# A change to a kernel

A Trainium2 kernel in raw Bass. Each change is traced through the code before it is run; then its result is given, and at the end why.

## The inputs

From the reference program:

~~~python
D_MODEL = 1024
BATCH = 1
SEQ = 512
DEPTH = 2
DEC_BATCH = 8
DEC_SEQ = 16
PAST_LEN = 256
CHUNK = 64
Q_BLOCK = 128
EPS = 1e-6
FOX_HEADS = 6
FOX_DIM = 64
FOX_W = FOX_HEADS * FOX_DIM
DSA_HEADS = 4
DSA_DIM = 64
DSA_W = DSA_HEADS * DSA_DIM
IDX_HEADS = 8
IDX_DIM = 32
TOPK_MAX = 256
MLA_HEADS = 6
MLA_Q_LORA = 256
MLA_KV_LORA = 128
MLA_NOPE = 64
MLA_ROPE = 32
MLA_V = 64
MLA_W = MLA_HEADS * MLA_V
ROPE_THETA = 10000.0
REL_BUCKETS = 32
REL_MAX_DIST = 128
D_FF = -(-8 * D_MODEL // (3 * 256)) * 256
IN_SPLITS = (FOX_W, FOX_W, FOX_W, FOX_HEADS,
             DSA_W, DSA_DIM, DSA_DIM, IDX_HEADS * IDX_DIM, IDX_DIM, IDX_HEADS,
             MLA_Q_LORA, MLA_KV_LORA, MLA_ROPE)
D_IN = sum(IN_SPLITS)
kernel_name = 'hybrid_streaming_encoder_step'
~~~

The reference program's inputs, by name, type and shape:

~~~text
x_prompt: float32 [1, 512, 1024]
x_sample: float32 [8, 16, 1024]
cache_fox_k: float32 [2, 8, 256, 6, 64]
cache_fox_v: float32 [2, 8, 256, 6, 64]
cache_fox_logf: float32 [2, 8, 256, 6]
cache_dsa_k: float32 [2, 8, 256, 64]
cache_dsa_v: float32 [2, 8, 256, 64]
cache_idx_k: float32 [2, 8, 256, 32]
cache_mla_ckv: float32 [2, 8, 256, 128]
cache_mla_kpe: float32 [2, 8, 256, 32]
rel_bias: float32 [32, 4]
norm_mix: float32 [2, 1024]
w_in: float32 [2, 1024, 2254]
fox_gq: float32 [2, 64]
fox_gk: float32 [2, 64]
fox_bf: float32 [2, 6]
dsa_gq: float32 [2, 64]
dsa_gk: float32 [2, 64]
idx_gk: float32 [2, 32]
mla_gqa: float32 [2, 256]
mla_wqb: float32 [2, 256, 576]
mla_gqn: float32 [2, 64]
mla_gqr: float32 [2, 32]
mla_gkv: float32 [2, 128]
mla_gkr: float32 [2, 32]
mla_wkvb: float32 [2, 128, 768]
mla_gkn: float32 [2, 64]
w_fox_out: float32 [2, 384, 1024]
w_dsa_out: float32 [2, 256, 1024]
w_mla_out: float32 [2, 384, 1024]
w_gate: float32 [2, 1024, 3072]
w_o: float32 [2, 1024, 1024]
norm_ffn: float32 [2, 1024]
w_ffn_in: float32 [2, 1024, 5632]
w_ffn_out: float32 [2, 2816, 1024]
~~~

## The kernel

This version passes the check below. Parts that the changes do not touch are left out, as marked.

~~~python
from contextlib import ExitStack
import concourse.bass as bass
from concourse import mybir
F32 = mybir.dt.float32
F32R = mybir.dt.float32r
BF16 = mybir.dt.bfloat16
ALU = mybir.AluOpType
ACT = mybir.ActivationFunctionType
AX = mybir.AxisListType
P = 128
D, DEPTH, SEQ, DECB, DECT, PAST = 1024, 2, 512, 8, 16, 256
FH, DH, MH, IH = 6, 4, 6, 8
HD, IDM, ROPE = 64, 32, 32
QL, KVL = 256, 128
DFF = 2816
TT = (SEQ + DECB * DECT) // P
PT_TILES = SEQ // P
NTOK = TT * P
HALF = NTOK // 2
KD = D // P
# ... lines 21 to 27 left out
GROUPS = [(1158, 384), (1542, 296), (0, 384), (384, 384), (768, 390), (1838, 416)]
FF_GROUPS = [8, 8, 6]
C_IN = 0
C_GATE = C_IN + 4 * len(GROUPS)
# ... lines 32 to 68 left out
for _n, _w in (("ident", P), ("ones", P), ("tri", P), ("btri", P), ("suffix", P), ("fchunk", P), ("fdec", P), ("delta", DECT), ("bsel", DECB), ("cos", TT * ROPE),
# ... lines 70 to 75 left out
for _n, _w in (("eye", P), ("causal", P), ("chunk", P), ("mfox", 240), ("mall", 240), ("rsel", DECB * HD), ("gsel", FH * P), ("fsel", 4 * FH * DECT)):
# ... lines 77 to 88 left out
DSA_ITEMS = [("dsa", h, t) for t in range(PT_TILES) for h in range(DH)] + [("dsas", None, b) for b in range(DECB)]
# ... lines 90 to 148 left out
HOME = {
# ... lines 150 to 155 left out
    "gnorm": 40960, "g1": 40960, "ff_act": 45056, "act": 47616, "kf": 47616, "g3": 48640, "rope_new": 52224,
    "qzm": 52736, "wz": 53760, "ktb0": 53760, "rope_past1": 55040, "ctb1": 57088, "g6": 56320, "p_d": 57856, "mv": 60032, "g7": 64000,
# ... lines 158 to 173 left out
    def __init__(self, sem, per_layer=0, credit=0):
        self.sem, self.per_layer, self.credit = sem, per_layer, credit
    def at(self, layer, n):
        return layer * self.per_layer + (self.credit + n)
def build_program(nc, io):
    ctx = ExitStack()
    with ctx:
        def sig(name, per_layer=0, credit=0):
            return Signal(ctx.enter_context(nc.semaphore(name)), per_layer, credit)
# ... lines 183 to 187 left out
        def place(name, shape, off, dt=F32):
            return nc.alloc_sbuf_tensor_at(name, shape, dt, offset=off)
# ... lines 190 to 201 left out
        def home(name, shape, dt=F32, of=None, off=0):
            at = r_pool + HOME[of or name] + off
            width = 2 if dt == BF16 else 4
            for n in shape[1:]:
                width *= n
            assert at + width <= nc.sbuf_usable_end, name
            return place(name, shape, at, dt)
# ... lines 209 to 223 left out
        gcol = place("gcol", [P, 5], r_gc)
        pen_streams = place("pen_streams", [P, PAST + P], r_pen, BF16)
        ssq = place("ssq", [P, RSLOT, 18], r_ss)
        rsq = place("rsq", [P, RSLOT, 18], r_rs)
        mx = place("mx", [P, 6, 4], r_sm)
        mhalf = place("mhalf", [P, 18], r_sm + 96)
        lnss = place("lnss", [P, 8], r_sm + 192)
        lnr = place("lnr", [P, 8], r_sm + 224)
        w8 = place("w8", [P, DECB], r_w8)
        top8 = place("top8", [P, 8], r_w8 + 32)
        x_sb = home("x_sb", [P, TT, D])
        xn = home("xn", [P, 2, D])
        gnorm = home("gnorm", [P, D])
# ... lines 237 to 242 stand in the diff
        ff_act = home("ff_act", [P, NTOK])
        raw += [home(f"raw{k}", [P, 1024], F32, "rx", 4096 * (k - 2)) for k in (2, 3)]
        h_full = [home(f"h_full{k}", [P, 4, NTOK], F32, "act", KD * NTOK * 4 * k + 4 * NTOK * 4) for k in range(2)]
        th_hi = home("th_hi", [P, 4, 4, HALF], F32R, "th")
        th_lo = home("th_lo", [P, 4, 4, HALF], F32R, "th", 16 * HALF * 4)
        w_sums = home("w_sums", [P, SUMS, 512], F32, "sums")
        part = home("part", [P, 3, HALF], F32, "ub")
        op_hi = [home(f"op_hi{k}", [P, 512], F32R, "sx", 4096 * k) for k in range(3)]
        op_lo = [home(f"op_lo{k}", [P, 512], F32R, "sx", 4096 * k + 2048) for k in range(3)]
        for k in range(2):
            for n, w in ((0, r_w + 8192), (1, r_w + 16384)):
                op_hi.append(place(f"op_hi{3 + 2 * k + n}", [P, 512], w + 4096 * k, F32R))
                op_lo.append(place(f"op_lo{3 + 2 * k + n}", [P, 512], w + 4096 * k + 2048, F32R))
# ... lines 256 to 258 left out
        p_d = home("p_d", [P, TT, 384])
# ... lines 260 to 321 left out
        bias = home("bias", [P, DH, 512])
        biasd = home("biasd", [DH * DECT, 384])
        zd = home("zd", [P, 2, DH * DECT])
# ... lines 325 to 331 left out
            return masks[0:rows, at + a:at + (w if b is None else b)]
        def gn(name):
            at, w = GAIN[name]
            return gains[:, at:at + w]
        def pen_of(t, a, b):
            return pen[:, PEN_AT[t] + a:PEN_AT[t] + b]
        ps = ctx.enter_context(nc.psum_tensor("ps", [P, 8, 512], F32))
        ident = cst("ident")
        STORED = 16 * TT
        chunk_landed = [sig(f"chunk_landed{k}", 16 * LANDED_IN_ALL[k]) for k in range(4)]
        hi_made, lo_made, w_used = sig("hi_made", MADE_IN_ALL), sig("lo_made", MADE_IN_ALL, 2), sig("w_used", MADE_IN_ALL, 2)
        h_copied, h_summed, t_made, th_made, th_split = sig("h_copied", 4), sig("h_summed", 2), sig("t_made", 4), sig("th_made", 4), sig("th_split", 4)
        first_out = sig("first_out", len(FAST))
        sums_made, part_made, silu_half = sig("sums_made", SUMS * len(FAST)), sig("part_made", 5 * len(FAST)), sig("silu_half", len(FAST))
# ... lines 346 to 351 stand in the diff
        ln_sum, ln_root, ln_xn = (sig(n, 2 * TT) for n in ("ln_sum", "ln_root", "ln_xn"))
        ln_tr, ln_hi, ln_lo = (sig(n, 4 * TT) for n in ("ln_tr", "ln_hi", "ln_lo"))
        row_groups = len(GROUPS) + 2 + 2 * len(FF_GROUPS)
        tile_done, proj_out = sig("tile_done", row_groups * (TT - 1)), sig("proj_out", len(GROUPS) * TT)
        x_added = sig("x_added", (2 + 2 * len(FF_GROUPS)) * TT, TT)
        y_done, mix_ready, y_used = sig("y_done", 2 * KD), sig("mix_ready", KD), sig("y_used", 3 * KD)
        g_done, g_moved, g_out = (sig("g_done", GATE_HALVES // 2), sig("g_moved", GATE_HALVES),
                                  [sig(f"g_out{k}", 16 * 3 * GATE_KEPT) for k in range(2)])
        g_in, g_ready, acc_made, mix_half = sig("g_in", 16 * GATE_KEPT), sig("g_ready", KD), sig("acc_made", KD), sig("mix_half", KD)
        at_hi, at_lo, vd_made = sig("at_hi", 1), sig("at_lo", 3), sig("vd_made", 1)
        plain_made, plain_high = sig("plain_made", FF_PLAIN), sig("plain_high", FF_PLAIN)
        silu_ready, act_ready = sig("silu_ready", DFF // P, 2), sig("act_ready", DFF // P, 2)
        sq_sum, sq_root = (sig(n, len(ROOT_WIDTHS)) for n in ("sq_sum", "sq_root"))
        it_scores, it_max, it_exp, it_sum, it_tr, it_pt, it_pv, it_out = (
# ... lines 366 to 381 left out
        pen_ready, bias_in = sig("pen_ready", PT_TILES), sig("bias_in", 16 * 3 * DH)
        store_fox, store_mla, store_dsa = sig("store_fox", 3 * STORED), sig("store_mla", 2 * STORED), sig("store_dsa", 3 * STORED)
        dve_tick, pe_tick, pool_tick, sp_tick = (sig(n) for n in ("dve_tick", "pe_tick", "pool_tick", "sp_tick"))
        def rows_bcast(ap, n):
            return bass.AP(tensor=ap.tensor, offset=ap.offset, ap=[list(ap.ap[0]), [0, n]] + [list(x) for x in ap.ap[1:]])
        def cols_bcast(ap, n):
            return bass.AP(tensor=ap.tensor, offset=ap.offset, ap=[list(x) for x in ap.ap] + [[0, n]])
        def stepped(ap, step, n):
            return bass.AP(tensor=ap.tensor, offset=ap.offset, ap=[list(ap.ap[0]), [step, n], list(ap.ap[-1])])
        def item_shape(i):
            kind, h, t = ALL_ITEMS[i]
            rows = {"foxs": 96, "mlas": 96, "dsas": DH * DECT}.get(kind, P)
# ... lines 394 to 397 left out
        def own_heads(at, b, src, pairs):
            cols = slice(SEQ + DECT * b, SEQ + DECT * b + DECT)
            return [(at[HD * e:HD * e + HD, 0:pairs, cols], stepped(src[HD * e:HD * e + HD, DECT * e:DECT * e + DECT], 2 * DECT, pairs))
                    for e in range(2)]
        SCALE = {"fox": HD ** -0.5, "mla": MD ** -0.5, "dsa": HD ** -0.5}
        y_rows = [io["y_prompt"].rearrange("b (t p) d -> (b t) p d", p=P)[t, :, :] for t in range(PT_TILES)]
        y_rows.append(io["y_sample"].rearrange("b s d -> (b s) d"))
        x_rows = [io["x_prompt"].rearrange("b (t p) d -> (b t) p d", p=P)[t, :, :] for t in range(PT_TILES)]
        x_rows.append(io["x_sample"].rearrange("b s d -> (b s) d"))
        def out_rows(name, layer, t):
            if t < PT_TILES:
                a = io["p_" + name]
                return a[layer, 0, t * P:(t + 1) * P]
# ... lines 411 to 417 stand in the diff
        gate_first = lambda c: raw[raw_slot(c)][:, 0:512]
        gate_second = lambda c: raw[raw_slot(c)][:, 512:1024]
        up_first = lambda c: raw[raw_slot(c + 1)][:, 0:512]
        up_second = lambda c: raw[raw_slot(c + 1)][:, 512:1024]
        T_AT = ((0, 0, 0), (1, 0, HALF), (2, 1, HALF), (3, 1, 0))
        T_COPIED = 3
        FIRST_PARTS = (slice(0, 2 * P), slice(2 * P, NTOK))
        first_bank = lambda q: 2 * q + 6
        bank_base = lambda q, j: first_bank(q) + 4 * (j % 2)
        block = ctx.enter_context(nc.Block())
        def own_wait(eng, tick):
# ... lines 429 to 440 stand in the diff
                    own_wait(sp, sp_tick)
                    sp.dma_start(raw[slot][:, 0:width], io["weights"][layer, c, :, 0:width]).then_inc(chunk_landed[slot].sem, 16)
                def load_gains(layer):
                    sp.dma_start(gains[:, :], io["gains"][layer].partition_broadcast(P)).then_inc(gains_in.sem, 16)
# ... lines 445 to 452 stand in the diff
                def past(name, b):
                    return io["cache_" + name][L, b].rearrange("(j p) n -> p j n", p=P)
                def all_past(name):
                    return io["cache_" + name][L].rearrange("b (j p) n -> p b j n", p=P)
                for c in range(4 if L else 2, C_GATE):
                    chunk(c, c % 2, 2 * GROUPS[c // 4][1])
                    if c == 3 and L == 0:
                        load_gains(0)
                        sp.dma_start(masks_f32[:, :], io["masks"]).then_inc(masks_in.sem, 16)
                    if c == 8:
                        sp.wait_ge(w_used.sem, w_used.at(L, 2))
                        own_wait(sp, sp_tick)
                        sp.dma_start(lf_past[:, :, :, :], io["cache_fox_logf"][L]).then_inc(lf_in.sem, 16)
                    if c == 5:
                        sp.dma_start(wkv[:, :, :].rearrange("p h d -> p (h d)"), io["mla_wkvb"][L]).then_inc(wq_in.sem, 16)
                        sp.dma_start(wqb[:, :, :], io["mla_wqb"][L].rearrange("(k p) n -> p k n", p=P)).then_inc(wq_in.sem, 16)
                    if c == 4:
                        if L == 0:
# ... lines 471 to 474 left out
                            sp.dma_start(io["bias_rows"].rearrange("h p n -> p h n"), bvec[:, :, :]).then_inc(tab_saved.sem, 16)
# ... lines 476 to 479 left out
                        sp.dma_start(iktb[:, :, :], io["cache_idx_kt"][L]).then_inc(iktb_in.sem, 16)
                for c in (C_GATE, C_GATE + 1, C_GATE + 2):
                    chunk(c, c % 2)
                sp.wait_ge(dsa_ready.sem, dsa_ready.at(L, TT))
                own_wait(sp, sp_tick)
                for t in range(TT):
                    sp.dma_start(out_rows("dsa_k", L, t), p_d[:, t, 256:320]).then_inc(store_dsa.sem, 16)
                    sp.dma_start(out_rows("dsa_v", L, t), p_d[:, t, 320:384]).then_inc(store_dsa.sem, 16)
# ... lines 488 to 497 left out
                def gate_store(k):
# ... lines 499 to 501 left out
                    sp.dma_start(io["gates"][m // 3, :, m % 3, half * HALF:(half + 1) * HALF], gst[:, half, :]).then_inc(g_out[half].sem, 16)
                for k in range(GATE_FIRST):
                    gate_store(k)
                    if k == 1:
                        chunk(C_GATE + 3, 1)
                    if k == 4:
                        chunk(C_GATE + 4, 0)
# ... lines 509 to 513 left out
                def fox_keys(b):
                    sp.dma_start(ktb[b % 4][:, :, :], io["cache_fox_kt"][L, b].rearrange("(r p) n -> p r n", p=P)).then_inc(ktb_in[b % 4].sem, 16)
                def latents(b):
                    sp.dma_start(ctb[b % 4][:, :], io["cache_mla_ckvt"][L, b]).then_inc(ctb_in[b % 4].sem, 16)
                def rope_keys(b):
                    sp.dma_start(rope_past[b % 4][:, :], io["cache_mla_kpet"][L, :, b, :]).then_inc(rope_in[b % 4].sem, 16)
                def bias_tables():
                    rows = io["bias_rows"]
                    for h in range(DH):
                        at = lambda off, ap: bass.AP(tensor=rows.tensor, offset=h * P * NTOK + off, ap=ap)
# ... lines 524 to 528 left out
                def gates_back(n):
                    sp.dma_start(graw[n][:, :, :], io["gates"][n]).then_inc(g_in.sem, 16)
                for step in range(N_ITEMS + 2):
                    if step == 0:
                        for k in range(1, GATE_FIRST // 2):
                            chunk(C_GATE + 4 + k, k % 2)
# ... lines 535 to 581 left out
                    if step == 71:
# ... lines 583 to 586 left out
                        sp.dma_start(ktbd[0][:, :, :], io["cache_dsa_kt"][L, :, 0:4, :]).then_inc(ktbd_in[0].sem, 16)
                        sp.dma_start(dv_past[:, :, :, :], all_past("dsa_v")).then_inc(dv_in.sem, 16)
                    if step == 73:
                        sp.wait_ge(tp_out.sem, tp_out.at(L, JOB["mla_streams", 0] + 1))
                        own_wait(sp, sp_tick)
                        sp.dma_start(ktbd[1][:, :, :], io["cache_dsa_kt"][L, :, 4:8, :]).then_inc(ktbd_in[1].sem, 16)
# ... lines 593 to 600 left out
                    for k in GATES_IN[step - 1] if step else ():
# ... lines 602 to 604 left out
                        if half:
                            chunk(C_GATE + 4 + m, m % 2)
                for n in range(KD - 2):
                    chunk(C_OUTS + 4 + n, n % 2)
# ... lines 609 to 618 left out
                sp.dma_start(gnorm[:, :], io["norms"][2 * L + 1].partition_broadcast(P)).then_inc(gnorm_in.sem, 16)
                for c in range(C_O + 2, C_FF):
                    chunk(c, c % 2)
                def ff_chunk(c):
# ... lines 623 to 632 left out
                    sp.dma_start(raw[raw_slot(c)][:, :], io["weights"][L, c]).then_inc(chunk_landed[raw_slot(c)].sem, 16)
                for c in range(C_FF, CHUNKS):
                    ff_chunk(c)
                sp.wait_ge(ln_xn.sem, ln_xn.at(L, 2 * TT))
                own_wait(sp, sp_tick)
                sp.dma_start(gnorm[:, :], io["norms"][2 * L + 2].partition_broadcast(P)).then_inc(gnorm_in.sem, 16)
                if L + 1 < DEPTH:
                    load_gains(L + 1)
                    for c in range(4):
                        chunk(c, c % 2, 2 * GROUPS[0][1], L + 1)
                for t in range(TT):
                    sp.wait_ge(x_added.sem, x_added.at(L, 7 * TT + t + 1))
                    own_wait(sp, sp_tick)
                    sp.dma_start(y_rows[t], x_sb[:, t, :]).then_inc(y_out.sem, 16)
            sp.wait_ge(y_out.sem, 16 * TT * DEPTH)
            sp.wait_ge(gnorm_in.sem, 16 * (2 * DEPTH + 1))
# ... lines 649 to 657 stand in the diff
            pe.wait_ge(ident_in.sem, 16)
            def w_of(c):
                high, low = split_of(c)
                return (high, 0), (high, 1), (low, 0)
            for L in range(DEPTH):
                def norm_transposes(q, t, L=L):
# ... lines 664 to 671 stand in the diff
                            last = pe.transpose(ps[:, norm_bank(q, j), k * P:(k + 1) * P],
                                                xn[:, t % 2, (4 * half + k) * P:(4 * half + k + 1) * P], ident)
                        last.then_inc(ln_tr.sem, 1)
                def row_part(c, width, x_pair, k0, first, last, bank, t):
                    for kk in range(2):
                        for n, (w, x) in enumerate(w_of(c)):
                            mm = pe.matmul(ps[:, bank % 8, 0:width], x_pair[x][:, k0 + kk, t * P:(t + 1) * P],
                                           w[:, kk * width:(kk + 1) * width],
                                           start=first and kk == 0 and n == 0, stop=last and kk == 1 and n == 2)
                    if t == TT - 1:
                        mm.then_inc(w_used.sem, 1)
                    elif last:
                        mm.then_inc(tile_done.sem, 1)
# ... lines 685 to 702 left out
                def gate_half(k):
# ... lines 704 to 708 left out
                    for kk in range(KD):
                        for n, (w, x) in enumerate(w_of(C_GATE + m)):
                            mm = pe.matmul(ps[:, 5, 0:HALF], w[:, kk * P:(kk + 1) * P], h_pair[x][:, kk, half * HALF:(half + 1) * HALF],
                                           start=kk == 0 and n == 0, stop=kk == KD - 1 and n == 2)
                    mm.then_inc((g_done, w_used)[half].sem, 1)
                def column_tile(pair, c, w0, nk, x_pair):
                    for kk in range(nk):
                        for n, (w, x) in enumerate(w_of(c)):
                            for half in range(2):
                                mm = pe.matmul(ps[:, 2 * pair + half, 0:HALF],
                                               w[:, (w0 + kk) * P:(w0 + kk + 1) * P],
                                               x_pair[x][:, kk, half * HALF:(half + 1) * HALF],
                                               start=kk == 0 and n == 0, stop=kk == nk - 1 and n == 2)
                    return mm
                if L == 0:
                    pe.wait_ge(tab_late.sem, 1)
                    norm_transposes(0, 0)
# ... lines 726 to 732 stand in the diff
                    for k in range(2):
# ... lines 734 to 739 stand in the diff
                for c in range(2, C_GATE):
                    g, k = divmod(c, 4)
                    row_chunk(c, GROUPS[g][1], h_pair, 2 * k, k == 0, k == 3, TT * g, lambda t: proj_bank_free(TT * g + t))
                def bank_of(j):
                    if j >= 2:
                        pe.wait_ge(tp_out.sem, tp_out.at(L, j - 1))
                    return 6 + j % 2
                def moved(j):
                    pe.wait_ge(tp_out.sem, tp_out.at(L, j))
                    own_wait(pe, pe_tick)
                def transposes(j, blocks):
                    bank = bank_of(j)
                    own_wait(pe, pe_tick)
# ... lines 753 to 756 left out
                def block(a, n):
                    return bass.AP(tensor=a.tensor, offset=a.offset + n * P, ap=[list(a.ap[0]), [1, P]])
                def pair_scores(i):
# ... lines 760 to 767 left out
                    for e in range(2):
                        r = slice(HD * e, HD * e + HD)
                        mm = pe.matmul(ps[:, (i + e) % 3, 0:width], q[r, t * P:(t + 1) * P], k[r, 0:width], start=True, stop=not masked)
                        if not masked:
                            mm.then_inc(it_scores.sem, 1)
# ... lines 773 to 776 left out
                    if masked:
                        for e in range(2):
                            pe.matmul(ps[:, (i + e) % 3, t * P:width], msk("eye"), msk("causal" if kind == "fox" else "chunk"),
                                      start=False, stop=True).then_inc(it_scores.sem, 1)
                def scores(i):
# ... lines 782 to 793 left out
                    if kind == "mla":
                        pe.matmul(out, qt[:, h, t * P:(t + 1) * P], kt[:, h, 0:width], start=True, stop=False)
                        mm = pe.matmul(ps[:, bank, t * P:width], msk("eye"), msk("chunk"), start=False, stop=True)
                    elif kind in ("foxs", "mlas"):
# ... lines 798 to 819 left out
                        mm = pe.matmul(ps[0:rows, bank, new], msk("eye", 0, rows, rows),
                                       msk("mfox" if kind == "foxs" else "mall", 112 - 16 * t, 240 - 16 * t, rows),
                                       start=False, stop=True)
                    else:
# ... lines 824 to 830 left out
                        mm = pe.matmul(out, msk("rsel", HD * t, HD * (t + 1)), pen_streams[:, :], start=False, stop=True)
                    mm.then_inc(it_scores.sem, 1)
# ... lines 833 to 846 left out
                def pair_values(i):
# ... lines 848 to 854 left out
                    for j in range(blocks):
                        for e in range(2):
                            v = {"fox": lambda: p_v[:, j, HD * (h - 1 + e):HD * (h + e)], "mla": lambda: mv[:, j, h - 1 + e, :],
                                 "dsa": lambda: v_dsa[:, j, :]}[kind]()
                            mm = pe.matmul(ps[HD * e:HD * e + HD, bank, 0:P], v, probs_t[:, (i - 1 + e) % 4, j * P:(j + 1) * P],
                                           start=j == 0, stop=j == blocks - 1)
                    mm.then_inc(it_pv.sem, 2)
                def values(i):
# ... lines 863 to 877 left out
                    for j in range(blocks):
                        first, last = j == 0, j == blocks - 1
                        if kind == "foxs":
                            for pair in range(FH // 2):
                                v = block(vc[s][:, j, :] if j < 2 else p_v[:, TT - 1, :], pair)
                                r = slice(32 * pair, 32 * pair + 32)
                                mm = pe.matmul(ps[r, 4, 0:P], pt[:, j * P + 32 * pair:j * P + 32 * pair + 32], v, start=first, stop=last)
                        if kind == "mlas":
                            c = ckvc[:, t, j, :] if j < 2 else ckv_new[:, :]
                            mm = pe.matmul(ps[0:96, 4, 0:KVL], pt[:, j * P:j * P + 96], c, start=first, stop=last)
                        if kind == "dsas":
                            v = dv_past[:, t, j, :] if j < 2 else v_dsa[:, TT - 1, :]
                            mm = pe.matmul(ps[0:rows, 4, 0:HD], pt[:, j * P:j * P + rows], v, start=first, stop=last)
                    mm.then_inc(it_pv.sem, 1)
                def beside(kind, n):
# ... lines 893 to 904 left out
                    if kind == "mla_expand":
                        moved(JOB["mla_latent", n] + 1)
                        for half in range(2):
                            bank = bank_of(j + half)
                            for k in range(2):
                                mm = pe.matmul(ps[:, bank, 0:288], ct[:, s, k, :], wqb[:, k, 288 * half:288 * half + 288],
                                               start=k == 0, stop=k == 1)
                            mm.then_inc(tp_done.sem, 1)
# ... lines 913 to 928 left out
                    if kind in ("foxs_out", "mlas_out", "dsas_out"):
                        i, rows = {"foxs_out": (I_FOXS, 96), "mlas_out": (I_MLAS, 96), "dsas_out": (I_DSAS, DH * DECT)}[kind]
                        pe.wait_ge(it_out.sem, it_out.at(L, i + n + 1))
                        transposes(j, [av[0:rows, s, :]])
                    if kind == "mla_streams":
                        moved(JOB["mlas_out", DECB - 1] + 1)
                        bank = bank_of(j)
                        for h in range(MH):
                            e, pair = h % 2, h // 2
                            mm = pe.matmul(ps[HD * e:HD * e + HD, bank, pair * P:(pair + 1) * P], wkv[:, h, HD:2 * HD], olt[:, h, :],
                                           start=True, stop=True)
                        mm.then_inc(tp_done.sem, 1)
# ... lines 941 to 951 left out
                pe.wait_ge(proj_out.sem, proj_out.at(L, TT * (len(GROUPS) - 1)))
                pe.wait_ge(dsa_ready.sem, dsa_ready.at(L, TT))
                for t in DSA_ORDER:
                    j = JOB["dsa", t]
                    transposes(j, [p_d[:, t, n * P:(n + 1) * P] for n in range(2)])
                    transposes(j + 1, [block(bkrep[:, t, :, :], 0), p_i[:, t, 0:P], p_i[:, t, P:2 * P], block(ikrep[:, t, :, :], 0)])
                    if t == 0:
                        pe.wait_ge(proj_out.sem, proj_out.at(L, TT * len(GROUPS)))
# ... lines 960 to 962 left out
                for t in range(PT_TILES):
                    terms = [("tri", t)] + [("ones", j) for j in range(t)]
                    for n, (m, j) in enumerate(terms):
                        mm = pe.matmul(ps[0:102, bank, t * P:(t + 1) * P], lfr[:, j, :], cst(m), start=n == 0, stop=n == len(terms) - 1)
                mm.then_inc(tp_done.sem, 1)
# ... lines 968 to 971 left out
                for half in range(2):
                    at = PAST * half
                    pe.matmul(ps[0:120, bank, at:at + P], lf_past[:, half, 0, :], cst("suffix"), start=True, stop=False)
                    pe.matmul(ps[0:120, bank, at:at + P], lf_past[:, half, 1, :], cst("ones"), start=False, stop=True)
                    mm = pe.matmul(ps[0:120, bank, at + P:at + PAST], lf_past[:, half, 1, :], cst("suffix"), start=True, stop=True)
                mm.then_inc(tp_done.sem, 1)
# ... lines 978 to 986 left out
                def index_scores(i):
                    if i == 0:
                        pe.wait_ge(zi_ready.sem, zi_ready.at(L, 1))
                        pe.wait_ge(iktb_in.sem, iktb_in.at(L, 16))
                        pe.wait_ge(proj_out.sem, proj_out.at(L, TT * len(GROUPS)))
# ... lines 992 to 996 left out
                    for j in range(4):
                        r = slice(IDM * j, IDM * j + IDM)
                        mm = pe.matmul(ps[:, j, PAST:PAST + P], zi[r, i, :], xt13[r, 2, SEQ:NTOK], start=False, stop=True)
                    mm.then_inc(ix_done.sem, 4)
                def index_sums(i):
# ... lines 1002 to 1004 left out
                    for j in range(4):
                        r = slice(32 * j, 32 * j + 32)
                        mm = pe.matmul(ps[r, 4, 0:PAST + P], wz[:, 2 * j + i, r], relus[:, j, :], start=i == 0, stop=i == 1)
                    mm.then_inc(ix_dec.sem, 4)
# ... lines 1009 to 1041 left out
                for n in range(KD):
                    c = C_OUTS + n
                    pe.wait_ge(lo_made.sem, lo_made.at(L, c + 1))
                    for j, (w0, k0, nk) in enumerate(BRANCHES):
# ... lines 1046 to 1050 left out
                        mm = column_tile(i % 4, c, w0, nk, (h_hi[:, k0:k0 + nk, :], h_lo[:, k0:k0 + nk, :]))
                        mm.then_inc((y_done, y_done, w_used)[j].sem, 1)
# ... lines 1053 to 1068 left out
                pe.wait_ge(ln_lo.sem, ln_lo.at(L, 2 * TT + 4))
                for part, cols in enumerate(FIRST_PARTS):
                    for u in range(2):
                        if part == 0:
                            pe.wait_ge(lo_made.sem, lo_made.at(L, MADE[C_FF + u]))
                        for kk in range(KD):
                            if part == 0 and kk == 4:
                                norm_transposes(1, 3 + u)
                            for n, (w, x) in enumerate(w_of(C_FF + u)):
                                mm = pe.matmul(ps[:, (6 + 2 * u + part) % 8, 0:cols.stop - cols.start], w[:, kk * P:(kk + 1) * P],
                                               h_pair[x][:, kk, cols], start=kk == 0 and n == 0, stop=kk == KD - 1 and n == 2)
                        if part:
                            mm.then_inc(w_used.sem, 1)
                    pe.wait_ge(ln_lo.sem, ln_lo.at(L, 4 * TT))
# ... lines 1083 to 1089 left out
                def product(c, i, bank, first):
                    pe.wait_ge(lo_made.sem, lo_made.at(L, BASE[c] + i + 1))
                    for kk in range(4):
# ... lines 1093 to 1096 left out
                        mm = pe.matmul(ps[:, bank, 0:HALF], op_lo[i][:, a], x_hi, start=False, stop=kk == 3, skip_group_check=not first)
                    mm.then_inc(w_used.sem, 1)
# ... lines 1099 to 1135 left out
                            pe.wait_ge(x_added.sem, x_added.at(L, added + n - 7))
                    for og in range(2):
                        for k in range(nk // 2):
                            if og == 0 and k == nk // 2 - 1:
                                pe.wait_ge(act_ready.sem, act_ready.at(L, j0))
                                own_wait(pe, pe_tick)
                            if q == len(FF_GROUPS) - 1 and og and k == nk // 2 - 2:
                                last_two(ROWS[q][-2], 512, act_pair, 2 * k, first_bank(q) + TT,
                                         lambda: norm_transposes(0, 0, L + 1) if L + 1 < DEPTH else None)
                                break
                            row_chunk(ROWS[q][nk // 2 * og + k], 512, act_pair, 2 * k, k == 0, k == nk // 2 - 1,
                                      first_bank(q) + TT * og, lambda t: act_bank_free(TT * og + t))
        @block.scalar
        def _(act):
# ... lines 1150 to 1155 stand in the diff
                    if c not in AHEAD:
                        act.wait_ge(w_used.sem, w_used.at(L, c - 3 if c < 4 else c - 1 if c < C_FF else MADE[c - 4]))
                    copy(split_of(c)[0][:, 0:width], raw[raw_slot(c)][:, 0:width]).then_inc(hi_made.sem, 1)
                def norm_hi(q):
                    def mean_square(t):
                        if q + L == 0:
                            act.wait_ge(x0_in[t].sem, 16)
                        else:
                            act.wait_ge(x_added.sem, x_added.at(L, TT + t + 1 if q else t + 1 - TT))
                        if t:
                            act.wait_ge(ln_sum.sem, ln_sum.at(L, TT * q + t))
                        act.activation(x_squares[:, :], x_sb[:, t, :], ACT.Square, scale=D ** -0.5,
                                       accum_out=lnss[:, t:t + 1]).then_inc(ln_sum.sem, 1)
                    ahead = 2 if q + L == 0 else 3
                    for t in range(ahead):
# ... lines 1171 to 1173 left out
                        if t == 0 and q == 0 and L:
                            hi(1, 1, 2 * GROUPS[0][1])
                    if q + L == 0:
# ... lines 1177 to 1180 left out
                        hi(0, 0, 2 * GROUPS[0][1])
                    for j in range(2 * TT):
# ... lines 1183 to 1186 left out
                        if j == 1 and q + L == 0:
                            hi(1, 1, 2 * GROUPS[0][1])
                        if half and t + ahead < TT:
                            mean_square(t + ahead)
                        if q and half and t >= T_COPIED:
                            act.wait_ge(ln_lo.sem, ln_lo.at(L, 2 * TT + j + 1))
# ... lines 1193 to 1195 left out
                if L:
                    hi(0, 0, 2 * GROUPS[0][1])
                norm_hi(0)
                act.wait_ge(y_out.sem, y_out.at(L, 0))
                proj = [lambda t: p_d[:, t, :], lambda t: p_i[:, t, :], lambda t: p_qk[:, t, 0:384],
                        lambda t: p_qk[:, t, 384:768], lambda t: p_v[:, t, :], lambda t: p_m[:, t, :]]
                for g, (_, width) in enumerate(GROUPS):
                    for k in range(4):
                        c = 4 * g + k + 1
                        if c > 1:
                            hi(c, c % 2, 2 * GROUPS[c // 4][1] if c < C_GATE else 1024)
# ... lines 1207 to 1475 left out
                for q, nk in enumerate(FF_GROUPS):
# ... lines 1477 to 1487 left out
                                act.activation(sg[:, jg % 2, 0:HALF], ps[:, bank % 8, 0:HALF], ACT.Silu).then_inc(silu_half.sem, 1)
                            if j + 1 < nk:
                                operand_hi(c + 2, i, BASE[c] + i + 1)
                            elif i == 4:
                                row_hi(ROWS[q][0], BASE[c] + 5)
                        act.wait_ge(part_made.sem, part_made.at(L, 5 * s + 5))
                        act.activation(sg[:, jg % 2, HALF:NTOK], part[:, 0, :], ACT.Silu).then_inc(silu_ready.sem, 1)
                    row_hi(ROWS[q][1], BASE[STEPS[q][-1]] + PRODUCTS)
                    for c in ROWS[q][2:]:
                        row_hi(c, MADE[c - 2])
                    if q + 1 < len(FF_GROUPS):
                        c = STEPS[q + 1][0]
                        for i in range(PRODUCTS):
# ... lines 1501 to 1506 stand in the diff
            pool.wait_ge(const_made.sem, 1)
            for L in range(DEPTH):
                def norm_roots():
                    for t in range(TT):
                        pool.wait_ge(ln_sum.sem, ln_sum.at(L, t + 1))
                        pool.tensor_tensor(lnss[:, t:t + 1], lnss[:, t:t + 1], lnss[:, 7:8], ALU.add)
                        pool.drain()
                        pool.tensor_tensor(lnr[:, t:t + 1], lnss[:, t:t + 1], mhalf[:, 0:1], ALU.pow).then_inc(ln_root.sem, 1)
                norm_roots()
                pool.wait_ge(ln_xn.sem, ln_xn.at(L, TT))
                pool.memset(wz[:, :, :], 0.0)
                pool.drain()
                pool.memset(zi[:, :, :], 0.0).then_inc(fills_made.sem, 1)
# ... lines 1520 to 1524 left out
                for n, width in enumerate(ROOT_WIDTHS):
                    if n == 1:
                        pool.wait_ge(proj_out.sem, proj_out.at(L, TT))
                        pool.tensor_copy(v_dsa[:, :, :], p_d[:, :, 320:384]).then_inc(vd_made.sem, 1)
# ... lines 1529 to 1556 left out
                for half in range(2):
                    k = slice(4 * half, 4 * half + 4)
                    pool.wait_ge(ln_lo.sem, ln_lo.at(L, 2 * TT + half + 1))
# ... lines 1560 to 1565 left out
                        pool.wait_ge(ln_tr.sem, ln_tr.at(L, 4 * TT))
                        pool.wait_ge(w_used.sem, w_used.at(L, MADE[C_FF + 1]))
                    else:
                        pool.wait_ge(lo_made.sem, lo_made.at(L, BASE[FAST[s - 1]] + 4))
                    pool.tensor_tensor(w_sums[:, 0, :], up_first(c), up_second(c), ALU.add).then_inc(sums_made.sem, 1)
                    pool.drain()
                    pool.tensor_tensor(w_sums[:, 1, :], w_sums[:, 0, :], gate_first(c), ALU.subtract).then_inc(sums_made.sem, 1)
                    pool.drain()
                    pool.tensor_tensor(w_sums[:, 2, :], gate_first(c), up_first(c), ALU.subtract).then_inc(sums_made.sem, 1)
                    if s:
                        pool.wait_ge(lo_made.sem, lo_made.at(L, BASE[FAST[s - 1]] + PRODUCTS))
                    pool.tensor_tensor(w_sums[:, 3, :], gate_second(c), w_sums[:, 1, :], ALU.subtract).then_inc(sums_made.sem, 1)
                    pool.drain()
        @block.vector
# ... lines 1580 to 1585 stand in the diff
            last.then_inc(tab_late.sem, 1)
            dve.wait_ge(const_made.sem, 1)
            for L in range(DEPTH):
                def step(ins):
                    dve.drain()
                    return ins
                def lo(c, slot, width=1024):
                    dve.wait_ge(hi_made.sem, hi_made.at(L, c + 1))
                    high, low = split_of(c)
                    dve.tensor_tensor(low[:, 0:width], raw[raw_slot(c)][:, 0:width], high[:, 0:width].bitcast(F32), ALU.subtract).then_inc(lo_made.sem, 1)
                def norm(q, added):
                    def rest(t):
                        for half in range(2):
                            j = 2 * t + half
                            dve.wait_ge(ln_hi.sem, ln_hi.at(L, 2 * TT * q + j + 1))
                            dst = slice(4 * half, 4 * half + 4), slice(t * P, (t + 1) * P)
                            dve.tensor_tensor(h_lo[:, dst[0], dst[1]], ps[:, norm_bank(q, j), :].rearrange("p (k n) -> p k n", k=4),
                                                         h_hi[:, dst[0], dst[1]].bitcast(F32), ALU.subtract).then_inc(ln_lo.sem, 1)
                    def scaled(t):
                        dve.wait_ge(ln_root.sem, ln_root.at(L, TT * q + t + 1))
                        if t >= 2:
                            dve.wait_ge(ln_tr.sem, ln_tr.at(L, 2 * TT * q + 2 * t - 2))
# ... lines 1608 to 1614 stand in the diff
                    elif L:
                        lo(1, 1, 2 * GROUPS[0][1])
                    added(2)
                    scaled(1)
                    if q + L == 0:
                        lo(0, 0, 2 * GROUPS[0][1])
                    rest(0)
                    if q + L == 0:
                        lo(1, 1, 2 * GROUPS[0][1])
                    added(3)
                    scaled(2)
                    rest(1)
                    added(4)
                    scaled(3)
# ... lines 1629 to 1632 left out
                def row_added(L, og, index, c, bank0, t):
# ... lines 1634 to 1637 left out
                    x = x_sb[:, t, bass.ds(og * 512, 512)]
# ... lines 1639 to 1642 left out
                LAST_ROWS = (1, 4 * len(GROUPS) + 8 + 8 * (len(FF_GROUPS) - 1) + 4, ROWS[-1][-1], first_bank(len(FF_GROUPS) - 1) + TT)
# ... lines 1644 to 1646 left out
                if L:
                    lo(0, 0, 2 * GROUPS[0][1])
# ... lines 1649 to 1670 left out
                def dsa_sums(t):
                    if t == 0:
                        dve.wait_ge(proj_out.sem, proj_out.at(L, 2 * TT))
                    mul(sq_a[:, 0:320], p_d[:, t, 0:320], p_d[:, t, 0:320])
# ... lines 1675 to 1678 left out
                def dsa_norm(t):
                    rooted(("dsa", t))
                    q = p_d[:, t, 0:256].rearrange("p (h d) -> p h d", d=HD)
                    mul(q, q, cols_bcast(root_of(("dsa", t), 0, 4), HD))
                    k, ik, iw = p_d[:, t, 256:320], p_i[:, t, 256:288], p_i[:, t, 288:296]
# ... lines 1684 to 1710 left out
                def latent_norm(t):
                    rooted(("latent", t))
                    for n, (a, b, g) in enumerate(LATENT):
                        last = dve.scalar_tensor_tensor(p_m[:, t, a:b], p_m[:, t, a:b], root_of(("latent", t), n, n + 1), gn(g), ALU.mult, ALU.mult)
# ... lines 1715 to 1722 left out
                for c in range(1, C_GATE + 1):
                    if c > 1:
                        lo(c, c % 2, 2 * GROUPS[c // 4][1] if c < C_GATE else 1024)
# ... lines 1726 to 1771 left out
                for whole, piece, rows in pieces:
                    last = dve.tensor_tensor(piece[96:rows, :], whole[96:rows, :], piece[96:rows, :], ALU.subtract)
# ... lines 1774 to 1782 left out
                def maxima(i):
# ... lines 1784 to 1787 left out
                    if kind[0:3] == "dsa":
                        dve.wait_ge(it_tr.sem, it_tr.at(L, i - 2))
                        if i == I_DSA:
                            dve.wait_ge(bias_in.sem, bias_in.at(L, 16 * 3 * DH))
# ... lines 1792 to 1811 left out
                def beside(kind, n):
                    s = n % 2
                    if kind == "index_sum":
# ... lines 1815 to 1820 left out
                        else:
                            last = dve.scalar_tensor_tensor(acc, relu[:, s, 0:w], scale, acc, ALU.mult, ALU.add)
# ... lines 1823 to 1918 left out
                for n in range(KD):
# ... lines 1920 to 1923 left out
                    for j, dst in enumerate((acc, term, term)):
# ... lines 1925 to 1932 left out
                        if j:
                            last = step(dve.tensor_tensor(acc, acc, term, ALU.add))
# ... lines 1935 to 1938 left out
                for og in range(2):
                    for k in range(4):
                        lo(C_O + 4 * og + k + 1, (k + 1) % 2)
                    if og == 0:
                        add_rows(0, 4 * len(GROUPS), C_O + 3, 0)
                norm(1, lambda t: row_added(L, 1, 4 * len(GROUPS) + 4, C_O + 7, TT, t))
                d0 = 4 * len(GROUPS) + 8
# ... lines 1946 to 2056 left out
def shape_constants():
# ... lines 2058 to 2064 left out
    half = ROPE // 2
# ... lines 2066 to 2069 left out
    rsel = (np.arange(P)[:, None, None, None] == DECT * np.arange(DECB)[None, :, None, None] + np.arange(DECT)) & np.ones((1, 1, DH, 1), bool)
    tables = {
        "ident": c == p, "eye": c == p, "ones": np.ones((P, P)), "tri": p <= c, "btri": (p // DECT == c // DECT) & (p <= c),
        "suffix": p > c, "causal": neg(c > p), "chunk": neg((p < 64) & (c >= 64)),
# ... lines 2074 to 2091 left out
def lay_out_weights(i):
# ... lines 2093 to 2103 left out
    rows(0, i["w_in"], GROUPS)
# ... lines 2105 to 2120 left out
OUTPUTS = [("y_prompt", (1, SEQ, D)), ("y_sample", (DECB, DECT, D))] + [
# ... lines 2122 to 2125 left out
def kernel(**inputs):
# ... lines 2127 to 2136 left out
        for at in (0, 64, 96):
            w[..., at:at + 4 * FH] = rows
        return w
    arrays = {
        "x_prompt": i["x_prompt"], "x_sample": i["x_sample"], "consts": consts, "masks": masks, "onehot": np.tile(onehot, (DH, 1)),
        "rel_bias": np.repeat(i["rel_bias"].T.reshape(DH * 32, 1), P, 1),
        "weights": lay_out_weights(i),
        "gains": np.concatenate([i[n] for n in ("mla_gqa", "mla_gkv", "mla_gkr", "mla_gqr", "fox_gk", "dsa_gk", "idx_gk", "fox_bf")], 1),
        "norms": np.concatenate([np.stack([i["norm_mix"], i["norm_ffn"]], 1).reshape(2 * DEPTH, D), np.zeros((1, D), np.float32)]),
# ... lines 2146 to 2156 left out
    io = {n: nc.dram_tensor(f"in_{n}", a.shape, F32, kind="ExternalInput").ap() for n, a in arrays.items()}
    for n, shape in OUTPUTS:
        io[n] = nc.dram_tensor(f"out_{n}", shape, F32, kind="ExternalOutput").ap()
    io["bias_rows"] = nc.dram_tensor("bias_rows", (DH, P, NTOK), F32, kind="Internal").ap()
    io["gates"] = nc.dram_tensor("gates", (KD, P, 3, NTOK), F32, kind="Internal").ap()
    build_program(nc, io)
    r = run_bass_kernel_spmd(nc, [{f"in_{n}": a for n, a in arrays.items()}], core_ids=[0])
    return tuple(r.results[0][f"out_{n}"] for n, _ in OUTPUTS)
~~~

## The check

Each version is built for the chip and then run in the instruction-level simulator with its race detector on. The run must end, and the outputs must be finite and agree with the reference within bounds. A version can fail by a data race, a semaphore race, a deadlock, NaN or inf, wrong values, a read of memory that it has not written, or a refusal by the build. The simulator fills memory that was never written with NaN and refuses most reads of bytes that still belong to an earlier tile.

## Change 1, to the kernel above

~~~diff
--- before.py
+++ after.py
@@ -237,6 +237,7 @@
         x_squares = home("x_squares", [P, D])
         masks_f32 = home("masks_f32", [P, NMASK])
         onehot = home("onehot", [P, NTOK])
+        ones, norm_row = home("ones", [P, P], F32, "p_d"), home("norm_row", [P, D // 4], F32, "p_d", 4 * P)
         relb = home("relb", [P, P])
         bvec = home("bvec", [P, DH, NTOK])
         sg = home("sg", [P, 2, NTOK])
@@ -346,6 +347,7 @@
         ident_in, const_in, tab_in, tab_done, tab_late, tab_early, tab_saved = (
             sig(n) for n in ("ident_in", "const_in", "tab_in", "tab_done", "tab_late", "tab_early", "tab_saved"))
         masks_in, masks_made = sig("masks_in"), sig("masks_made")
+        ones_made, gain_out, gain_moved, gain_copied = (sig(n) for n in ("ones_made", "gain_out", "gain_moved", "gain_copied"))
         x0_in, const_made = [sig(f"x0_in{t}") for t in range(TT)], sig("const_made")
         wq_in, gains_in, gcol_made, fills_made = sig("wq_in", 16 * 2), sig("gains_in", 16 * 2), sig("gcol_made", 1), sig("fills_made", 4)
         gnorm_in, x_in, y_out = sig("gnorm_in", 16 * 2), sig("x_in", 16 * TT), sig("y_out", 16 * TT)
@@ -411,7 +413,7 @@
             a = io["s_" + name]
             return a.rearrange("l b s h d -> l (b s) h d")[layer] if len(a.shape) == 5 else a.rearrange("l b s d -> l (b s) d")[layer]
         def norm_bank(q, j):
-            return 2 + j % 3 if q else 6 + j % 2
+            return (2 if q else 5) + j % 3
         def operand_raw(c, i):
             total, k, a = OPERANDS[i]
             return w_sums[:, total - 1, :] if total else raw[raw_slot(c + k)][:, a:a + 512]
@@ -429,12 +431,14 @@
             eng.sem_inc(tick.sem, 1)
         @block.sync
         def _(sp):
+            row = norm_row[:, :]
+            strips = bass.AP(tensor=row.tensor, offset=row.offset, ap=[[32 * row.ap[0][0], 4], [1, D // 4]])
+            sp.dma_start(strips, io["norms"][0].rearrange("(a n) -> a n", a=4)).then_inc(gnorm_in.sem, 16)
             sp.dma_start(onehot[:, :], io["onehot"]).then_inc(tab_in.sem, 16)
             sp.dma_start(relb[:, :], io["rel_bias"]).then_inc(tab_in.sem, 16)
             sp.dma_start(x_sb[:, 0, :], x_rows[0]).then_inc(x0_in[0].sem, 16)
             sp.dma_start(consts[:, 0:P], io["consts"][:, 0:P]).then_inc(ident_in.sem, 16)
             sp.dma_start(x_sb[:, 1, :], x_rows[1]).then_inc(x0_in[1].sem, 16)
-            sp.dma_start(gnorm[:, :], io["norms"][0].partition_broadcast(P)).then_inc(gnorm_in.sem, 16)
             for L in range(DEPTH):
                 def chunk(c, slot, width=1024, layer=L):
                     sp.wait_ge(lo_made.sem, lo_made.at(layer, c - 1))
@@ -445,8 +449,8 @@
                     sp.dma_start(gcol[:, :], io["gcol"][layer]).then_inc(gains_in.sem, 16)
                 if L == 0:
                     chunk(0, 0, 2 * GROUPS[0][1])
+                    chunk(1, 1, 2 * GROUPS[0][1])
                     sp.dma_start(x_sb[:, 2, :], x_rows[2]).then_inc(x0_in[2].sem, 16)
-                    chunk(1, 1, 2 * GROUPS[0][1])
                     for t in range(3, TT):
                         sp.dma_start(x_sb[:, t, :], x_rows[t]).then_inc(x0_in[t].sem, 16)
                     sp.dma_start(consts[:, P:NCONST], io["consts"][:, P:NCONST]).then_inc(const_in.sem, 16)
@@ -649,9 +653,18 @@
         @block.tensor
         def _(pe):
             pe.sem_inc(w_used.sem, w_used.credit)
+            pe.wait_ge(gnorm_in.sem, 16)
+            pe.wait_ge(ones_made.sem, 1)
+            for k in range(4):
+                mm = pe.matmul(ps[:, 6 + k // 2, D // 4 * (k % 2):D // 4 * (k % 2) + D // 4], ones[32 * k:32 * k + 1, :],
+                               norm_row[32 * k:32 * k + 1, :], start=True, stop=True)
+            mm.then_inc(gain_out.sem, 1)
             pe.wait_ge(tab_in.sem, 32)
             for half in range(2):
                 for h in range(DH):
+                    if (half, h) == (0, DH - 1):
+                        pe.wait_ge(gain_moved.sem, 1)
+                        pe.wait_ge(gain_copied.sem, 1)
                     r = slice(32 * h, 32 * h + 32)
                     mm = pe.matmul(ps[:, 2 * h + half, 0:HALF], relb[r, :], onehot[r, half * HALF:(half + 1) * HALF], start=True, stop=True)
             mm.then_inc(tab_done.sem, 1)
@@ -664,8 +677,8 @@
                     pe.wait_ge(ln_xn.sem, ln_xn.at(L, TT * q + t + 1))
                     for half in range(2):
                         j = 2 * t + half
-                        if j >= 3 - (q == 0):
-                            pe.wait_ge(ln_lo.sem, ln_lo.at(L, 2 * TT * q + j - 1 - q))
+                        if j >= 3:
+                            pe.wait_ge(ln_lo.sem, ln_lo.at(L, 2 * TT * q + j - 2))
                         if q and j - 3 >= 2 * T_COPIED:
                             pe.wait_ge(h_copied.sem, h_copied.at(L, j - 2 - 2 * T_COPIED))
                         for k in range(4):
@@ -726,7 +739,6 @@
                 norm_transposes(0, 1)
                 if L == 0:
                     pe.wait_ge(tab_early.sem, 1)
-                    pe.wait_ge(const_in.sem, 16)
                 pe.wait_ge(lo_made.sem, lo_made.at(L, 2))
                 for t in range(TT):
                     pe.wait_ge(ln_lo.sem, ln_lo.at(L, 2 * t + 2))
@@ -734,6 +746,8 @@
                         row_part(k, GROUPS[0][1], h_pair, 2 * k, k == 0, False, t, t)
                     if t + 2 < TT:
                         norm_transposes(0, t + 2)
+                if L == 0:
+                    pe.wait_ge(const_in.sem, 16)
                 def proj_bank_free(n):
                     if n >= 8:
                         pe.wait_ge(proj_out.sem, proj_out.at(L, n - 7))
@@ -1150,6 +1164,8 @@
             def copy(dst, src, scale=1.0):
                 return act.activation(dst, src, ACT.Copy, scale=scale)
             act.sem_inc(silu_ready.sem, silu_ready.credit)
+            act.wait_ge(gain_out.sem, 1)
+            copy(gnorm[:, 0:512], ps[:, 6, :]).then_inc(gain_moved.sem, 1)
             for L in range(DEPTH):
                 def hi(c, slot, width=1024):
                     act.wait_ge(chunk_landed[raw_slot(c)].sem, chunk_landed[raw_slot(c)].at(L, 16 * LANDED[c]))
@@ -1501,6 +1517,7 @@
                             operand_hi(c, i, MADE[c - 3] if i < 3 else MADE[c - 2] if i < 5 else MADE[c - 1])
         @block.gpsimd
         def _(pool):
+            pool.memset(ones[:, :], 1.0).then_inc(ones_made.sem, 1)
             pool.memset(mhalf[:, :], -0.5)
             pool.drain()
             pool.memset(lnss[:, 7:8], EPS).then_inc(const_made.sem, 1)
@@ -1580,6 +1597,8 @@
         def _(dve):
             for s in (lo_made, act_ready, x_added):
                 dve.sem_inc(s.sem, s.credit)
+            dve.wait_ge(gain_out.sem, 1)
+            dve.tensor_copy(gnorm[:, 512:1024], ps[:, 7, :]).then_inc(gain_copied.sem, 1)
             dve.wait_ge(tab_done.sem, 1)
             for h in range(DH - 1, 1, -1):
                 last = dve.tensor_copy(bvec[:, h, :].rearrange("p (a b) -> p a b", a=2), ps[:, 2 * h:2 * h + 2, 0:HALF])
@@ -1608,7 +1627,11 @@
                         dve.scalar_tensor_tensor(xn[:, t % 2, :], x_sb[:, t, :], lnr[:, t:t + 1], gnorm[:, :], ALU.mult, ALU.mult).then_inc(ln_xn.sem, 1)
                     added(0)
                     added(1)
-                    dve.wait_ge(gnorm_in.sem, gnorm_in.at(L, 16 * (q + 1)))
+                    if q + L == 0:
+                        dve.wait_ge(gain_moved.sem, 1)
+                        dve.wait_ge(gain_copied.sem, 1)
+                    else:
+                        dve.wait_ge(gnorm_in.sem, gnorm_in.at(L, 16 * (q + 1)))
                     scaled(0)
                     if q:
                         lo(C_FF + 1, 1)
~~~

### Trace

1. The hunks, in order.
- `ones` [128,128] and `norm_row` [128,256], fp32, are placed in the bytes of `p_d`, at 57856..58368 and 58368..59392.
- New semaphores: `ones_made`, `gain_out`, `gain_moved`, `gain_copied`.
- `norm_bank(0, j)` goes from `6 + j % 2` to `5 + j % 3`.
- Sync: the `gnorm` broadcast DMA is replaced by a four-row DMA into `norm_row`. `chunk(1, ...)` moves ahead of `x_sb[:, 2, :]`.
- Tensor: four K=1 matmuls go into banks 6 and 7, and two waits stand before the table matmul (0, 3). The reuse wait of `norm_transposes` changes. The `const_in` wait moves below the first row parts.
- Scalar copies bank 6 to `gnorm[:, 0:512]`; Vector copies bank 7 to `gnorm[:, 512:1024]`; Pool fills `ones`.
- The first norm waits for the two copies instead of `gnorm_in`.

2. The strip DMA. The destination is `ap=[[32 * row.ap[0][0], 4], [1, D // 4]]`, that is partitions 0, 32, 64, 96 with 256 contiguous floats each. The source is `norms[0]` viewed as [4,256], so strip k holds gains 256k..256k+255. Partition movement is entirely in dim 0, which the Trainium skill's DMA page says is where the DGE takes the partition. The compute-engine rule of one row per step does not apply to a DMA. Only those four rows are read later, so the other 124 rows stay unwritten and unread.

3. The four matmuls. k=0: bank 6, columns 0..255; k=1: bank 6, 256..511; k=2: bank 7, 0..255; k=3: bank 7, 256..511. The stationary operand is [1,128] of ones and the moving operand is [1,256], both starting at partition 32k, a legal row position. The output is [128,256], and every partition gets 1.0 times the gain in fp32. `start=True` in k=1 clears bank 6's bits but not its data, and nothing accumulates afterwards, so k=0's columns survive. Pool writes `ones` under `ones_made`, and the DMA writes the strips under `gnorm_in` 16; PE waits for both.

4. Can two of these matmuls collide? k=0 and k=1 use different row groups and one bank, as do k=2 and k=3. The Trainium skill's PSUM page says different row tiles must not write one bank at the same time, and that software has to see to it. Nothing is placed between k=0 and k=1. The visible table matmuls put row strip h into banks 2h and 2h+1, so they do not share a bank this way. On silicon this is a real exposure. In the instruction-level simulator, matmuls of one PE queue writing disjoint columns conflict only if the detector models row-tile concurrency; the same skill states that matmuls start and complete in program order. This stays open as the main risk.

5. Evacuation. `mm.then_inc(gain_out.sem, 1)` sits on k=3, and in-order matmul completion covers k=0..2. Scalar reads only bank 6 and Vector only bank 7, so the two readers do not meet in a bank. Meanwhile PE goes on to tables (0,0), (0,1), (0,2), which are banks 0, 2, 4. Table (0,3) writes bank 6, and (1,3) later writes bank 7; both come after the waits on `gain_moved` and `gain_copied`. Banks 1, 3, 5 hold no gain.

6. Deadlock at startup? Pool's memset is its first instruction, and the strip DMA is the first on sync. Scalar needs only `gain_out`; Vector needs only `gain_out` before `tab_done`. PE then gets both copies. No wait points back at PE's own later work.

7. Reordered loads. `chunk(1)` waits for `lo_made.at(0, 0)`, which is the credit 2, raised by Vector before its new wait. It needs no x tile. x tile 2 only arrives later under `x0_in[2]`.

8. Readers of `gnorm`. `scaled(0)` waits for both copy semaphores when q+L is 0, so the Vector engine's own write is waited for too. For (L,q)=(0,1) the wait remains 32: strip DMA plus the `norms[1]` load. The final count 16·5 also holds: one strip and two loads per layer. The second load's guard is in left-out lines.

9. Bytes of `p_d`. Scalar and Vector writes come after each engine's `gain_out` wait, so an alias written by them cannot overtake the matmul reads. Masks are loaded after chunk 3, which waits for two `lo` results, which Vector makes after `tab_done`. The homes of `onehot` and `relb` are left out, so overlap with them cannot be decided.

10. New norm banks in layer 0. j=0,1,2 use 5,6,7; j=3 returns to 5 and waits `ln_lo` 1, which is j=0's last read. j=9 uses bank 5 and waits 7, covering j=6. Are the table banks free? `tab_late` is on the h=2 copy after h=3, so it covers banks 4..7, bank 5 included. `row_part` uses bank t, 0..4, so it is disjoint from 5..7.

11. Does bank 5 clash at the layer boundary? The last q has `first_bank` 10: og=0 fills 2..6, og=1 fills 7,0,1,2,3. The early `norm_transposes(0, 0, L+1)` writes 5 and 6, holding og=0 tiles 3 and 4. It waits for `ln_xn`, made after `added(0)` and `added(1)` of the og=1 rows, which in Vector's order follow the og=0 additions. j=2 uses bank 7, which `added(0)` has drained. For q=1 the new expression gives j−2, as before.

12. The moved `const_in` wait. Row parts read weights and h; the transposes read `ident`, in the first P columns, which have `ident_in`. The later constants, such as `cst("tri")`, are used after the new place.

13. The riskiest new accesses are the pairs of row tiles in banks 6 and 7; in-order completion on one queue with disjoint columns supports correct values in the simulator, without removing the silicon hazard. The waits, bank rotation and gain data otherwise close. The forecast is a pass, with a PSUM conflict as the leading alternative.

Verdict before the run: it passes the check (chance of passing: 69 in 100).

### Result

The version failed with a data race.

~~~text
PsumBankConflict: PSUM bank conflict (core 0): PE WRITE(ps) and the earlier PE WRITE(ps) both use PSUM bank 6, partitions 0-31, and nothing orders them: the earlier instruction is PE instruction #1 and engine PE is only synchronized with PE instructions through #0. PSUM collision: two Tensor Engine matmuls from different row tiles (stationary operands at SBUF partitions 0 and 32, tiling mode 32x128) write the same PSUM bank quadrant (partitions 0-127 and 0-127) without ordering. The PE array runs different row tiles of one tiling mode concurrently; on trn2 this is NRT error 1004 (PSUM_COLLISION) at 4 or more fp32 columns per matmul and silently wrong sums at 1-2 columns.
Prior Instruction I-1818 :  PE Matmult wait:S[ones_made]>=1 out=[dt.float32@ps_set+3072:[[4096, 128], [1, 256]]] in=[dt.float32@norm_row_85_set:[[256, 1], [1, 256]], dt.float32@ones_84_set:[[128, 1], [1, 128]]] start_tensor_calc=True stop_tensor_calc=True tile_size=(32, 128) tile_position=(0, 0) 
Current Instruction I-1819 :  PE Matmult out=[dt.float32@ps_set+3328:[[4096, 128], [1, 256]]] in=[dt.float32@norm_row_85_set+8192:[[256, 1], [1, 256]], dt.float32@ones_84_set+4096:[[128, 1], [1, 128]]] start_tensor_calc=True stop_tensor_calc=True tile_size=(32, 128) tile_position=(32, 0) 
~~~

## Trying a fix

Step 4 found this fault. I-1818 and I-1819 are k=0 and k=1: stationary operands at partitions 0 and 32, both into bank 6, nothing ordering them. k=2 and k=3 repeat it in bank 7. Banks 4+k separate the row tiles; the table's wait then belongs before bank 4.

~~~diff
--- before.py
+++ after.py
@@ -657,5 +657,5 @@
             pe.wait_ge(ones_made.sem, 1)
             for k in range(4):
-                mm = pe.matmul(ps[:, 6 + k // 2, D // 4 * (k % 2):D // 4 * (k % 2) + D // 4], ones[32 * k:32 * k + 1, :],
+                mm = pe.matmul(ps[:, 4 + k, 0:D // 4], ones[32 * k:32 * k + 1, :],
                                norm_row[32 * k:32 * k + 1, :], start=True, stop=True)
             mm.then_inc(gain_out.sem, 1)
@@ -663,5 +663,5 @@
             for half in range(2):
                 for h in range(DH):
-                    if (half, h) == (0, DH - 1):
+                    if (half, h) == (0, DH - 2):
                         pe.wait_ge(gain_moved.sem, 1)
                         pe.wait_ge(gain_copied.sem, 1)
@@ -1166,5 +1166,5 @@
             act.sem_inc(silu_ready.sem, silu_ready.credit)
             act.wait_ge(gain_out.sem, 1)
-            copy(gnorm[:, 0:512], ps[:, 6, :]).then_inc(gain_moved.sem, 1)
+            copy(gnorm[:, 0:512].rearrange("p (a b) -> p a b", a=2), ps[:, 4:6, 0:D // 4]).then_inc(gain_moved.sem, 1)
             for L in range(DEPTH):
                 def hi(c, slot, width=1024):
@@ -1599,5 +1599,5 @@
                 dve.sem_inc(s.sem, s.credit)
             dve.wait_ge(gain_out.sem, 1)
-            dve.tensor_copy(gnorm[:, 512:1024], ps[:, 7, :]).then_inc(gain_copied.sem, 1)
+            dve.tensor_copy(gnorm[:, 512:1024].rearrange("p (a b) -> p a b", a=2), ps[:, 6:8, 0:D // 4]).then_inc(gain_copied.sem, 1)
             dve.wait_ge(tab_done.sem, 1)
             for h in range(DH - 1, 1, -1):
~~~

Each gain matmul now has its own bank, 4 to 7. Scalar reads 4 and 5, Vector 6 and 7, while the tensor engine writes only table banks 0 and 2 before waiting for both copies. Gains keep their column order. The earlier wait closes no cycle, since both copies need only `gain_out`. The remaining risk is a fault hidden until now, in the unprinted homes or the moved waits. Chance of passing: 82 in 100.

The patched version passed the check.

The pass confirms that one bank per row tile, with the waits ahead of table matmul (0, 2), satisfies the check; the patched version was not run on a chip. The patch cures the fault and keeps the whole change. It gives up one overlap: table matmul (0, 2) may no longer run beside the two copies. The pairs in banks 6 and 7 were mended together, so neither was tested alone.

## Why change 1 failed

The deciding rule is on the Trainium skill's PSUM page: different row tiles must not write one bank and quadrant at the same time, and software must order them. Before the change no gain matmul existed, since a broadcast DMA filled `gnorm`, and each table strip kept its own two banks. The fault would show on a chip too: that page reports `PSUM_COLLISION`, error 1004, measured for such writes at four or more columns.

The trace in hindsight. Step 4 found the exact pairs and the exact rule, then stepped back: the matmuls "conflict only if the detector models row-tile concurrency", and completion in program order was offered as support. Step 13 repeated that. Completion order does not keep two streams apart: as the message says, the array runs different row tiles of one tiling mode concurrently. The check was stated to include a race detector, so an unordered pair under a stated hardware rule should have been forecast as a failure by a data race.

The printed code was enough: partition starts 0 and 32, bank `6 + k // 2`, nothing between. Step 4 itself observed that the neighbouring table matmuls keep each row strip in its own banks.

Step 11's conclusion stands, since the patched version keeps the same bank rotation and passes, but part of its support is not printed. `LAST_ROWS` puts the og=1 tile 0 in bank 7, which fits the claim that `added(0)` drains it, but the call that hands `added` to `norm` for q=0 is left out; the drain of banks 5 and 6 rests on Vector's order across left-out lines.

To carry over. When matmuls of one tiling mode that use only part of the array's rows start at different partitions among 0, 32, 64 and 96, check that no two row tiles write one PSUM bank and quadrant without a wait for the earlier one's completion or an explicit drain between them; disjoint columns and in-order completion do not make it safe.
